# A change to a kernel

A Trainium2 kernel in Tile for eight cores. Each change is traced through the code before it is run; then its result is given, and at the end why.

## The inputs

From the reference program:

~~~python
D_MODEL = 2048
BATCH = 1
SEQ = 256
DEPTH = 1
MIX_W = D_MODEL // 2
M_HEADS = 4
M_DH = MIX_W // M_HEADS
M_CONV = 4
M_CHUNK = 128
DA_HEADS = 8
DA_DH = MIX_W // (2 * DA_HEADS)
SB_HEADS = 8
SB_DH = MIX_W // SB_HEADS
Q_BLOCK = 128
N_BRANCH = 3
D_FF = ((8 * D_MODEL // 3 + 255) // 256) * 256
FF_CONV = 3
N_MOD = 6
EPS = 1e-6
IN_SIZES = (MIX_W, MIX_W, MIX_W, MIX_W, M_HEADS, M_HEADS,
            MIX_W, MIX_W, MIX_W,
            MIX_W, MIX_W, MIX_W,
            D_MODEL, D_MODEL, D_MODEL)
N_IN = sum(IN_SIZES)
kernel_name = "hybrid_mlstm_diffattn_stickbreak_convffn"
_drawn_inputs = setup_float32
def setup_float32(seed: int = 0) -> dict:
    key = jax.random.key(0)
    ks = jax.random.split(key, 24)
    nrm = jax.random.normal
    L, D = DEPTH, D_MODEL
    return {
        "x": nrm(ks[0], (BATCH, SEQ, D), jnp.float32),
        "c": nrm(ks[1], (BATCH, D), jnp.float32),
        "w_ada": nrm(ks[2], (L, D, N_MOD * D), jnp.float32) * (0.5 * D ** -0.5),
        "b_ada": nrm(ks[3], (L, N_MOD * D), jnp.float32) * 0.02,
        "g_mix": 1.0 + 0.02 * nrm(ks[4], (L, D), jnp.float32),
        "g_ffn": 1.0 + 0.02 * nrm(ks[5], (L, D), jnp.float32),
        "w_in": nrm(ks[6], (L, D, N_IN), jnp.float32) * D ** -0.5,
        "b_gate_if": jnp.concatenate([0.1 * nrm(ks[7], (L, M_HEADS), jnp.float32),
                                      3.0 + 0.5 * nrm(ks[8], (L, M_HEADS), jnp.float32)], axis=-1),
        "w_mconv": nrm(ks[9], (L, M_CONV, 2 * MIX_W), jnp.float32) * M_CONV ** -0.5,
        "g_mout": 1.0 + 0.02 * nrm(ks[10], (L, M_HEADS, M_DH), jnp.float32),
        "g_dq": 1.0 + 0.02 * nrm(ks[11], (L, DA_DH), jnp.float32),
        "g_dk": 1.0 + 0.02 * nrm(ks[12], (L, DA_DH), jnp.float32),
        "lam_q1": 0.1 * nrm(ks[13], (L, DA_DH), jnp.float32),
        "lam_k1": 0.1 * nrm(ks[14], (L, DA_DH), jnp.float32),
        "lam_q2": 0.1 * nrm(ks[15], (L, DA_DH), jnp.float32),
        "lam_k2": 0.1 * nrm(ks[16], (L, DA_DH), jnp.float32),
        "g_dsub": 1.0 + 0.02 * nrm(ks[17], (L, 2 * DA_DH), jnp.float32),
        "w_branch": nrm(ks[18], (L, N_BRANCH, MIX_W, D), jnp.float32) * MIX_W ** -0.5,
        "w_out": nrm(ks[19], (L, D, D), jnp.float32) * D ** -0.5,
        "w_up": nrm(ks[20], (L, D, 2 * D_FF), jnp.float32) * D ** -0.5,
        "w_ffconv": nrm(ks[21], (L, FF_CONV, D_FF), jnp.float32) * FF_CONV ** -0.5,
        "w_down": nrm(ks[22], (L, D_FF, D), jnp.float32) * D_FF ** -0.5,
    }
def setup_float32(seed=0):
    import zlib
    import numpy as np
    out = dict(_drawn_inputs(seed))
    spreads = {}
    factors = {'g_mix': 8.0,
     'g_ffn': 8.0,
     'g_mout': 8.0,
     'g_dq': 8.0,
     'g_dk': 8.0,
     'lam_q1': 8.0,
     'lam_k1': 8.0,
     'lam_q2': 8.0,
     'lam_k2': 8.0,
     'g_dsub': 8.0}
    for name, (base, spread) in spreads.items():
        noise = np.random.default_rng([zlib.crc32(name.encode()), seed]).standard_normal(out[name].shape)
        drawn = base * np.exp(spread * noise) if base else spread * noise
        out[name] = __import__('jax').numpy.asarray(drawn.astype(out[name].dtype))
    for name, factor in factors.items():
        out[name] = (out[name] * factor).astype(out[name].dtype)
    return out
def setup_inputs():
    return {k: jnp.asarray(v).astype(jnp.bfloat16) for k, v in setup_float32(0).items()}
~~~

## The kernel

This version passes the check below.

~~~python
from concourse import mybir
import concourse.bass as bass
from concourse.replica_groups import get_hbm_peer
BF = mybir.dt.bfloat16
FH = mybir.dt.float16
F32 = mybir.dt.float32
AF = mybir.ActivationFunctionType
OP = mybir.AluOpType
AX = mybir.AxisListType
EPS = 1e-6
G8 = [list(range(8))]
def input_shard_spec():
    c8 = ("core_a", "core_b", "hbm")
    return {
        "w_branch": (None, None, None, c8),
        "w_out": (None, None, c8),
        "w_down": (None, c8, None),
        "w_ffconv": (None, None, c8),
    }
def kernel(tc, ins, outs):
    nc = tc.nc
    V, S, T, P, SP = nc.vector, nc.scalar, nc.tensor, nc.gpsimd, nc.sync
    out = outs[0][0]
    pid = SP.partition_id()
    pidv = V.partition_id()
    pida = S.partition_id()
    ev = pidv % 2
    pidp = P.partition_id()
    ea = pida % 2
    import contextlib
    with contextlib.ExitStack() as ctx:
        cp = ctx.enter_context(tc.sbuf_pool(name="const", bufs=1))
        ap_ = ctx.enter_context(tc.sbuf_pool(name="act", bufs=1))
        wr = ctx.enter_context(tc.sbuf_pool(name="wring", bufs=21))
        tp = ctx.enter_context(tc.sbuf_pool(name="tmp", bufs=2))
        pz = ctx.enter_context(tc.psum_pool(name="pz", bufs=4))
        pq = ctx.enter_context(tc.psum_pool(name="pq", bufs=4))
        def zt():
            return pz.tile([128, 512], F32, name="z", tag="z")
        def qt(shape=(128, 512), dt=F32):
            return pq.tile(list(shape), dt, name="q", tag="q")
        PIN = tc.keep_in_program_order
        class InOrder:
            def __getattr__(self, name):
                return lambda *a, **kw: PIN(getattr(nc.tensor, name)(*a, **kw))
        T = InOrder()
        loads = []
        after = []
        def load(o, i):
            n = o.shape[-1]
            for f in ((0, n // 2), (n // 2, n)) if n >= 1024 else ((0, n),):
                if n >= 1024:
                    load1(o[:, f[0]:f[1]], i[:, f[0]:f[1]])
                elif len(o.shape) == 3 and (o.shape[1] * n >= 2048 or n == 448):
                    m = o.shape[1] // 2
                    load1(o[:, 0:m, :], i[:, 0:m, :])
                    load1(o[:, m:, :], i[:, m:, :])
                else:
                    load1(o, i)
        def load1(o, i, eng=None):
            d = (eng or SP).dma_start(out=o, in_=i)
            while after:
                tc.add_manual_dep(
                    d.ins, after.pop().ins.name,
                    mybir.DependencyInfo(mybir.DependencyClass.Sync, mybir.DependencyReason.DATA),
                    reason="behind the gather")
            if eng is None:
                if len(loads) >= 12:
                    tc.add_manual_dep(
                        d.ins, loads[-3 if 46 < len(loads) < 74 else -4].ins.name,
                        mybir.DependencyInfo(mybir.DependencyClass.Sync, mybir.DependencyReason.DATA),
                        reason="pace")
                loads.append(d)
            return d
        def wtile(shape=(128, 8, 256)):
            return wr.tile(list(shape), BF, name="w", tag="w")
        class Halves:
            def __init__(self, a, b):
                self.t = (a, b)
            def __getitem__(self, idx):
                p_, k, c = idx
                return self.t[k // 8][p_, k % 8, c]
        w_in = ins["w_in"][0].rearrange("(k p) n -> p k n", p=128)
        w_ada = ins["w_ada"][0].rearrange("(k p) n -> p k n", p=128)
        x = ins["x"][0]
        x_r = cp.tile([128, 512], BF, name="x_r")
        SP.dma_start(out=x_r[:], in_=x[bass.ds(pid * 32, 32), :].rearrange("t (q f) -> q t f", q=4))
        def load_w(src, cols):
            ts = [wtile(), wtile()]
            col0 = 0
            for off, n in cols:
                for kk in range(2):
                    load(ts[kk][:, :, col0:col0 + n], src[:, 8 * kk:8 * kk + 8, bass.ds(off, n)])
                col0 += n
            return Halves(*ts)
        wif_r = cp.tile([128, 2, 8], BF, name="wif_r")
        wa = {}
        wa[1] = load_w(w_ada, [(pid * 256 + 2048, 256)])
        wa[0] = load_w(w_ada, [(pid * 256, 256)])
        rowA = cp.tile([128, 128], BF, name="rowA")
        NB = 48
        rowB = cp.tile([NB, 128], BF, name="rowB")
        P.memset(rowB[:], 0.0)
        R_C, R_GM, R_BA = 0, 16, 32
        R_GF, R_MC, R_FC, R_GO, R_GQ, R_GK, R_GS = 0, 16, 24, 42, 43, 44, 45
        def ld(o, i):
            S.dma_start(out=o, in_=i)
        def ldp(o, i):
            P.dma_start(out=o, in_=i)
        ld(rowA[R_C:R_C + 16, :], ins["c"][0].rearrange("(a b) -> a b", b=128))
        ld(rowA[R_BA:R_BA + 96, :], ins["b_ada"][0].rearrange("(a b) -> a b", b=128))
        ld(rowA[R_GM:R_GM + 16, :], ins["g_mix"][0].rearrange("(a b) -> a b", b=128))
        fc = ins["w_ffconv"][0]
        lamv = cp.tile([128, 4, 64], BF, name="lamv")
        bif = cp.tile([1, 2], BF, name="bif")
        def fcol(n, j, i):
            r = R_FC + 5 * j + i if i < 5 else R_FC + 15 + j
            return vb[0:n, r:r + 1]
        id32 = cp.tile([128, 128], F32, name="id32")
        P.memset(id32[:], 1.0)
        P.affine_select(out=id32[:], in_=id32[:], pattern=[[-1, 128]], compare_op=OP.is_equal, fill=0.0, base=0, channel_multiplier=1)
        idb = cp.tile([128, 128], BF, name="idb")
        V.tensor_copy(idb[:], id32[:])
        idh = cp.tile([128, 128], FH, name="idh")
        V.tensor_copy(idh[:], id32[:])
        mneg = cp.tile([128, 128], BF, name="mneg")
        P.memset(mneg[:], 0.0)
        P.affine_select(out=mneg[:], in_=mneg[:], pattern=[[-1, 128]], compare_op=OP.is_ge, fill=-1e30, base=0, channel_multiplier=1)
        mneg1 = cp.tile([128, 128], BF, name="mneg1")
        P.memset(mneg1[:], 0.0)
        P.affine_select(out=mneg1[:], in_=mneg1[:], pattern=[[-1, 128]], compare_op=OP.is_gt, fill=-1e30, base=0, channel_multiplier=1)
        one32 = cp.tile([128, 256], F32, name="one32")
        P.memset(one32[:], 1.0)
        oneb = cp.tile([128, 128], BF, name="oneb")
        P.memset(oneb[:], 1.0)
        blk = cp.tile([128, 128], F32, name="blk")
        P.memset(blk[:], 0.0)
        P.memset(blk[0:64, 0:64], 1.0)
        P.memset(blk[64:128, 64:128], 1.0)
        mod4 = cp.tile([128, 4, 32], F32, name="mod4")
        V.tensor_reduce(mod4[:, 0, :], id32[:].rearrange("p (a b) -> p b a", b=32), AX.X, OP.add)
        for a in range(1, 4):
            V.tensor_copy(mod4[:, a, :], mod4[:, 0, :])
        epsc = cp.tile([128, 1], F32, name="epsc")
        P.memset(epsc[:], EPS)
        mhalf = cp.tile([128, 2], F32, name="mhalf")
        P.memset(mhalf[:], -0.5)
        def rsq(o, i, scale):
            n = o.shape[-1]
            if n > 2:
                S.activation(o, i, AF.Ln, scale=scale, bias=epsc[:, 0:1])
                S.activation(o, o, AF.Exp, scale=-0.5)
            else:
                V.tensor_scalar(o, i, scale, EPS, OP.mult, OP.add)
                P.tensor_tensor(o, o, mhalf[:, 0:n], OP.pow)
        def silu2(o, e, y):
            S.activation(e, y, AF.Tanh, scale=0.5)
            V.scalar_tensor_tensor(o, e, 1.0, y, OP.add, OP.mult)
        ag_m1 = cp.tile([128, 8, 4], F32, name="ag_m1")
        wif8 = cp.tile([128, 8, 2, 8], BF, name="wif8")
        ag_d = cp.tile([128, 8, 256], FH, name="ag_d")
        ag_s = cp.tile([128, 8, 256], FH, name="ag_s")
        ag_m = [cp.tile([128, 8, 128], FH, name=f"ag_mm{h}") for h in range(2)]
        xTg = cp.tile([128, 8, 16, 32], FH, name="xTg")
        xg2 = xTg[:].bitcast(BF).rearrange("p r k t -> p (r k t)")
        ag_g = [xg2[:, 2048 * h:2048 * h + 2048].rearrange("p (r b f) -> p r b f", r=8, b=2) for h in range(2)]
        dqk = cp.tile([128, 2, 256], FH, name="dqk")
        sqk = cp.tile([128, 2, 256], FH, name="sqk")
        vds = cp.tile([128, 2, 2, 128], FH, name="vds")
        mqk = cp.tile([128, 2, 2, 256], FH, name="mqk")
        vmo = cp.tile([128, 2, 2, 256], FH, name="vmo")
        ag_x = [cp.tile([128, 8, 260], BF, name=f"ag_x{h}") for h in range(2)]
        shared = [t[:] for t in [ag_m1, wif8, ag_d, ag_s, *ag_m, xTg, *ag_x, dqk, sqk, vds, mqk, vmo]]
        cc = ctx.enter_context(tc.collective(replica_groups=G8, shared_outs=shared, sems=22))
        a2a = [t.rearrange("p r b f -> p r (b f)") for t in ag_g]
        fin = [t[:].bitcast(BF) for t in (ag_d, ag_s)]
        sem_i = [0]
        def gather(dst, src, pat, kind="repeat"):
            s = cc.sems[sem_i[0]]
            sem_i[0] += 1
            inc = cc.remote_dma_broadcast_einops(dst, src, remote_sem=s, **{kind: pat})
            trig = cc.last_trigger
            cc.wait_inc(s, inc, acquire=[dst])
            return trig
        def exchange(dst, src):
            s = cc.sems[sem_i[0]]
            sem_i[0] += 1
            n = 0
            for arm in tc.SwitchCoreId(engines=[mybir.EngineType.Pool], n=128):
                e = arm.logical % 2
                nb = get_hbm_peer(arm.pa)
                n = nb.peer_dma_mask.bit_count()
                cc.remote_dma(dst[:, e], src(e), remote_sem=s, pid=nb.peer_pid,
                              routing_id=nb.peer_routing_id, dma_engine_mask=nb.peer_dma_mask)
            cc.wait_inc(s, n, acquire=[dst[:]])
        ss = cp.tile([128, 2], F32, name="ss")
        xh = cp.tile([128, 512], FH, name="xh")
        PIN(V.scalar_tensor_tensor(xh[:], x_r[:], 1.0, x_r[:], OP.mult, OP.mult, accum_out=ss[:, 0:1]))
        pv = qt((128, 128), BF)
        T.transpose(pv[:], rowA[:], idb[:])
        vt = cp.tile([128, 128], F32, name="vt")
        V.tensor_copy(vt[:], pv[:])
        bad = cp.tile([128, 6, 2], F32, name="bad")
        V.tensor_copy(bad[:], vt[:, R_BA:R_BA + 96].rearrange("p (j n) -> p j n", j=6)[:, :, bass.ds(pidv * 2, 2)])
        th = tp.tile([128, 16], F32, name="thc", tag="thc")
        sc_ = cp.tile([128, 16], FH, name="sc_")
        tnh = S.activation(th[:], vt[:, R_C:R_C + 16], AF.Tanh, scale=0.5)
        with tc.issue_after(tnh.ins):
            for r, n in ((R_GQ, "g_dq"), (R_GK, "g_dk")):
                for q in range(2):
                    ld(rowB[r:r + 1, 64 * q:64 * q + 64], ins[n][:, :])
            ld(rowB[R_GS:R_GS + 1, :], ins["g_dsub"][:, :])
            ld(wif_r[:], ins["w_in"][0][bass.ds(pida * 256, 256), 4096:4104].rearrange("(a p) n -> p a n", p=128))
            hid = pida // 2
            ld(rowB[R_MC:R_MC + 8, :],
               ins["w_mconv"][0][:, bass.ds(hid * 256 + ea * 1024, 256)].rearrange("j (a b) -> j a b", b=128))
            ld(bif[:, 0:1], ins["b_gate_if"][:, bass.ds(hid, 1)])
            ld(bif[:, 1:2], ins["b_gate_if"][:, bass.ds(hid + 4, 1)])
            ld(rowB[R_GO:R_GO + 1, :], ins["g_mout"][0].flatten()[bass.ds(pida * 128, 128)].rearrange("(a b) -> a b", b=128))
        V.tensor_scalar(th[:], th[:], 1.0, 0.5, OP.add, OP.mult)
        V.tensor_tensor(sc_[:], th[:], vt[:, R_C:R_C + 16], OP.mult)
        p = qt((128, 1))
        T.matmul(p[:], mod4[:].rearrange("p a b -> p (a b)"), ss[:, 0:1], start=True, stop=True)
        rsq(ss[:, 1:2], p[:], 1.0 / 2048)
        V.tensor_scalar(xh[:], x_r[:], ss[:, 1:2], None, OP.mult)
        p = qt((128, 4, 128), FH)
        for j in range(4):
            T.transpose(p[:, j, :], xh[:, j * 128:(j + 1) * 128], idh[:])
        xts = cp.tile([128, 4, 4, 32], FH, name="xts")
        for q in range(4):
            V.tensor_copy(xts[:, q, :, :], p[:, :, 32 * q:32 * q + 32])
        sendx = gather(xTg[:], xts[:].rearrange("p q j t -> p (q j) t"), "R p k t -> S p R k t")
        def ada(w, ps, j0):
            for b in range(2):
                for k in range(16):
                    T.matmul(ps[:, j0 + b:j0 + b + 1], w[:, k, b * 128:(b + 1) * 128], sc_[:, k:k + 1], start=(k == 0), stop=(k == 15))
        pm = qt((128, 4))
        ada(wa[1], pm, 0)
        ada(wa[0], pm, 2)
        m1 = cp.tile([128, 4], F32, name="m1")
        V.tensor_tensor(m1[:, 0:2], pm[:, 0:2], bad[:, 1, :], OP.add)
        m1op = V.tensor_tensor(m1[:, 2:4], pm[:, 2:4], bad[:, 0, :], OP.add)
        gather(ag_m1[:], m1[:], "R p f -> S p R f")
        with tc.issue_after(cc.last_trigger.ins):
            ldp(rowB[R_GF:R_GF + 16, :], ins["g_ffn"][0].rearrange("(a b) -> a b", b=128))
            ldp(rowB[R_FC:R_FC + 15, :], fc[:, 0:640].rearrange("j (a b) -> j a b", b=128))
            ldp(rowB[R_FC + 15:R_FC + 18, 0:64], fc[:, 640:704])
            for i, n in enumerate(("lam_q1", "lam_k1", "lam_q2", "lam_k2")):
                ldp(lamv[:, i, :], ins[n][0].partition_broadcast(128))
            x_own = cp.tile([128, 2, 256], BF, name="x_own")
            ldp(x_own[:], x[:, bass.ds(pidp * 256, 256)].rearrange("(c p) n -> p c n", p=128))
        a1 = cp.tile([128, 8, 2], F32, name="a1")
        V.scalar_tensor_tensor(a1[:], ag_m1[:, :, 0:2], 1.0, vt[:, R_GM:R_GM + 16].rearrange("p (r b) -> p r b", b=2), OP.add, OP.mult)
        hTs = [ap_.tile([128, 4, 256], FH, name=f"hT{i}", tag=f"b8a{i}") for i in range(4)]
        for k in range(16):
            o = hTs[k // 4][:, k % 4, :].rearrange("p (r t) -> p r t", r=8)
            b = k % 2
            if k % 3 != 2:
                V.tensor_scalar(o, xTg[:, :, k, :], a1[:, k // 2, b:b + 1], ag_m1[:, k // 2, 2 + b:3 + b], OP.mult, OP.add)
            else:
                S.activation(o, xTg[:, :, k, :], AF.Identity, scale=a1[:, k // 2, b:b + 1], bias=ag_m1[:, k // 2, 2 + b:3 + b])
        after.append(m1op)
        gather(wif8[:], wif_r[:], "R p a n -> S p R a n")
        pj, pe_ = pid // 2, pid % 2
        wU = {}
        for u, off, st_ in (("mqk", 0, 1024), ("mvo", 2048, 1024), ("dqk", 4104, 1024), ("sqk", 7176, 1024), ("dsv", 6152, 3072)):
            wU[u] = load_w(w_in, [(pj * 256 + pe_ * st_ + off, 256)])
        wg = [load_w(w_in, [(pid * 256 + 10248 + 2048 * j, 256)]) for j in range(3)]
        wb = []
        wbr = ins["w_branch"][0].rearrange("j (k p) n -> p j k n", p=128)
        for j in (1, 0, 2):
            t = wtile()
            load(t[:], wbr[:, j, :, :])
            wb.append(t)
        wov = ins["w_out"][0].rearrange("(k p) n -> p k n", p=128)
        wo_t = [wtile(), wtile()]
        for kk in range(2):
            load(wo_t[kk][:], wov[:, 8 * kk:8 * kk + 8, :])
        wo = Halves(*wo_t)
        for j in (2, 4, 3):
            wa[j] = load_w(w_ada, [(pid * 256 + 2048 * j, 256)])
        w_up = ins["w_up"][0].rearrange("(k p) (g n) -> p k g n", p=128, g=2)
        wup = []
        for g in range(2):
            wup.append(Halves(wtile(), wtile()))
        for kk in range(2):
            for g in range(2):
                load(wup[g].t[kk][:], w_up[:, 8 * kk:8 * kk + 8, g, bass.ds(pid * 704, 256)])
        wur = [[], []]
        for kk in range(4):
            for g in range(2):
                t = wtile((128, 4, 512) if g == 0 else (128, 4, 448))
                load(t[:, :, 0:448], w_up[:, 4 * kk:4 * kk + 4, g, bass.ds(pid * 704 + 256, 448)])
                wur[g].append(t)
        wdn = []
        for q in range(6):
            t = wtile((128, 2048))
            n = 128 if q < 5 else 64
            load(t[0:n, :], ins["w_down"][0][q * 128:q * 128 + n, :])
            wdn.append(t)
        wa[5] = load_w(w_ada, [(pid * 256 + 2048 * 5, 256)])
        def feat_mm(w, apart=True):
            zz = zt()
            for b in range(2):
                if b and apart:
                    zz = zt()
                for k in range(16):
                    T.matmul(zz[:, b * 256:b * 256 + 256], w[:, k, b * 128:(b + 1) * 128], hTs[k // 4][:, k % 4, :], start=(k == 0), stop=(k == 15))
                yield zz
        def tok_mm(w):
            zz = zt()
            for c in range(2):
                for k in range(16):
                    T.matmul(zz[:, c * 256:c * 256 + 256], hTs[k // 4][:, k % 4, c * 128:(c + 1) * 128], w[:, k, :], start=(k == 0), stop=(k == 15))
                yield zz
        def sel(n, m):
            return bass.ds(ev * n, m), bass.ds(n - ev * n, m)
        sc2v = cp.tile([128, 2], F32, name="sc2v")
        V.memset(sc2v[:, 0:1], float(128 ** -0.5))
        V.memset(sc2v[:, 1:2], 1.0)
        esel = cp.tile([128, 2], F32, name="esel")
        V.tensor_copy(esel[:, 1:2], sc2v[:, bass.ds(ev, 1)])
        snd_d = cp.tile([128, 256], FH, name="snd_d")
        snd_s = cp.tile([128, 256], FH, name="snd_s")
        snd_v = cp.tile([128, 2, 128], FH, name="snd_v")
        qd = cp.tile([128, 2, 256], FH, name="qd")
        V.memset(qd[:], 0.0)
        Em = cp.tile([128, 2, 256], F32, name="Em")
        fl = cp.tile([128, 2], F32, name="fl")
        def mlstm_gates():
            pg = qt((128, 2, 2))
            for c in range(2):
                for k in range(16):
                    T.matmul(pg[:, c, :], hTs[k // 4][:, k % 4, c * 128:(c + 1) * 128], wif[:, k, :], start=(k == 0), stop=(k == 15))
            gcol = cp.tile([128, 2, 2], F32, name="gcol")
            V.tensor_copy(gcol[:], pg[:])
            yield
            pr = qt((128, 512))
            for g in range(2):
                for c in range(2):
                    T.matmul(pr[0:1, g * 256 + c * 128:g * 256 + c * 128 + 128], gcol[:, c, g:g + 1], id32[:], start=True, stop=True)
            bif32 = cp.tile([1, 2], F32, name="bif32")
            PIN(V.tensor_copy(bif32[:], bif[:]))
            gr = ap_.tile([1, 8, 256], F32, name="gr", tag="b8b")
            V.tensor_scalar(gr[:, 0, :], pr[0:1, 0:256], bif32[:, 0:1], None, OP.add)
            V.tensor_scalar(gr[:, 1, :], pr[0:1, 256:512], bif32[:, 1:2], None, OP.add)
            S.activation(gr[:, 2, :], gr[:, 1, :], AF.Abs)
            S.activation(gr[:, 2, :], gr[:, 2, :], AF.Exp, scale=-1.0)
            yield
            PIN(S.activation(gr[:, 2, :], gr[:, 2, :], AF.Ln, bias=1.0))
            V.scalar_tensor_tensor(gr[:, 2, :], gr[:, 1, :], 0.0, gr[:, 2, :], OP.min, OP.subtract)
            V.tensor_tensor_scan(gr[:, 3, :], one32[0:1, :], gr[:, 2, :], 0.0, OP.mult, OP.add)
            V.tensor_tensor(gr[:, 4, :], gr[:, 0, :], gr[:, 3, :], OP.subtract)
            V.tensor_tensor_scan(gr[:, 5, :], gr[:, 4, :], gr[:, 4, :], 0.0, OP.max, OP.max)
            V.tensor_scalar(gr[:, 6, :], gr[:, 5, :], -1.0, None, OP.mult)
            V.tensor_tensor(gr[:, 7, :], gr[:, 6, :], gr[:, 3, :], OP.subtract)
            yield
            pb = qt((128, 512))
            T.matmul(pb[:, 0:256], one32[0:1, 0:128], gr[:, 6, :], start=True, stop=True)
            for i, r in enumerate((4, 7)):
                for c in range(2):
                    T.matmul(pb[:, 256 + 2 * i + c:257 + 2 * i + c], gr[:, r, c * 128:(c + 1) * 128], one32[0:1, 0:1], start=True, stop=True)
            gc = cp.tile([128, 4], F32, name="gc")
            V.tensor_copy(gc[:], pb[:, 256:260])
            S.activation(fl[:], gc[:, 2:4], AF.Exp)
            for c in range(2):
                V.tensor_scalar(Em[:, c, c * 128:256], pb[:, c * 128:256], gc[:, c:c + 1], 0.0, OP.add, OP.min)
                S.activation(Em[:, c, c * 128:256], Em[:, c, c * 128:256], AF.Exp)
                P.affine_select(out=Em[:, c, c * 128:c * 128 + 128], in_=Em[:, c, c * 128:c * 128 + 128], pattern=[[1, 128]], compare_op=OP.is_ge, fill=0.0, base=0, channel_multiplier=-1)
        gg = mlstm_gates()
        zm = [zt(), zt()]
        for k in range(16):
            for b in range(2):
                T.matmul(zm[b][:, 0:256], wU["mqk"][:, k, b * 128:(b + 1) * 128], hTs[k // 4][:, k % 4, :], start=(k == 0), stop=(k == 15))
        def conv_m(zz, b):
            y = tp.tile([128, 256], F32, name="y", tag="cv")
            base = R_MC + b
            z0 = zz[:, 0:256]
            PIN(V.tensor_scalar(y[:], z0, vb[:, base + 6:base + 7], None, OP.mult))
            for sft in range(1, 4):
                j = 3 - sft
                V.scalar_tensor_tensor(y[:, sft:256], z0[:, 0:256 - sft], vb[:, base + 2 * j:base + 2 * j + 1], y[:, sft:256], OP.mult, OP.add)
            t_ = tp.tile([128, 256], F32, name="t_", tag="cv2")
            S.activation(t_[:], y[:], AF.Tanh, scale=0.5)
            V.scalar_tensor_tensor(mqk[:, bass.ds(ev, 1), b, :], t_[:], 1.0, y[:], OP.add, OP.mult)
        pv = qt((128, 128), BF)
        T.transpose(pv[:, 0:NB], rowB[:], idb[0:NB, 0:NB])
        vb = cp.tile([128, NB], F32, name="vb")
        PIN(V.tensor_copy(vb[:], pv[:, 0:NB]))
        wif = cp.tile([128, 16, 2], BF, name="wif")
        hv = pidv // 2
        PIN(V.tensor_copy(wif[:, :, 0:1], wif8[:].rearrange("p r a n -> p (r a) n")[:, :, bass.ds(hv, 1)]))
        PIN(V.tensor_copy(wif[:, :, 1:2], wif8[:].rearrange("p r a n -> p (r a) n")[:, :, bass.ds(hv + 4, 1)]))
        for b in range(2):
            conv_m(zm[b], b)
        exchange(mqk, lambda e: mqk[:, e])
        g_o = tok_mm(wU["mvo"])
        zo = next(g_o)
        next(gg, None)
        next(g_o)
        next(gg, None)
        S.copy(vmo[:, bass.ds(ea, 1), :, :].rearrange("p a c n -> p (a c n)"), zo[:])
        exchange(vmo, lambda e: vmo[:, e])
        zd = zt()
        for k in range(16):
            for b in range(2):
                T.matmul(zd[:, b * 256:b * 256 + 256], wU["dqk"][:, k, b * 128:(b + 1) * 128], hTs[k // 4][:, k % 4, :], start=(k + b == 0), stop=(k + b == 16))
        next(gg, None)
        gk8 = cp.tile([128, 2], F32, name="gk8")
        V.tensor_scalar(gk8[:, 0:1], vb[:, R_GQ:R_GQ + 1], 0.125, None, OP.mult)
        V.tensor_copy(gk8[:, 1:2], vb[:, R_GK:R_GK + 1])
        V.tensor_copy(esel[:, 0:1], gk8[:, bass.ds(ev, 1)])
        sqr = tp.tile([128, 512], F32, name="sqr", tag="f2k")
        S.activation(sqr[:], zd[:], AF.Square)
        g_s = feat_mm(wU["sqk"], apart=False)
        zs = next(g_s)
        pr = qt()
        for i in range(2):
            T.matmul(pr[:, 256 * i:256 * i + 256], blk[:], sqr[:, 256 * i:256 * i + 256], start=True, stop=True)
        rsd = tp.tile([128, 512], F32, name="rsd", tag="f2k")
        rsq(rsd[:], pr[:], 1.0 / 64)
        next(gg, None)
        next(g_s)
        own, oth = sel(256, 256)
        sqf = sqk[:].rearrange("p a t -> p (a t)")
        dqf = dqk[:].rearrange("p a t -> p (a t)")
        V.scalar_tensor_tensor(snd_d[:], zd[:, oth], esel[:, 0:1], rsd[:, oth], OP.mult, OP.mult)
        V.scalar_tensor_tensor(dqf[:, own], zd[:, own], esel[:, 0:1], rsd[:, own], OP.mult, OP.mult)
        exchange(dqk, lambda e: snd_d[:])
        V.tensor_scalar(snd_s[:], zs[:, oth], esel[:, 1:2], None, OP.mult)
        V.tensor_scalar(sqf[:, own], zs[:, own], esel[:, 1:2], None, OP.mult)
        exchange(sqk, lambda e: snd_s[:])
        class Ordered:
            def __init__(self, eng):
                self.eng = eng
            def __getattr__(self, name):
                return lambda *a, **kw: PIN(getattr(self.eng, name)(*a, **kw))
        VO, SO, PO = Ordered(V), Ordered(S), Ordered(P)
        def rsq_small(o, i, scale):
            VO.tensor_scalar(o, i, scale, EPS, OP.mult, OP.add)
            PO.tensor_tensor(o, o, mhalf[:, 0:o.shape[-1]], OP.pow)
        def gather_o(dst, src, pat):
            return gather(dst, src, pat)
        lj = tp.tile([128, 2, 64], F32, name="lj", tag="lj")
        ls = cp.tile([128, 4], F32, name="ls")
        for i in range(2):
            VO.scalar_tensor_tensor(lj[:, i, :], lamv[:, 2 * i, :], 1.0, lamv[:, 2 * i + 1, :], OP.mult, OP.mult, accum_out=ls[:, i:i + 1])
        gs8 = cp.tile([128, 1], F32, name="gs8")
        VO.tensor_scalar(gs8[:], vb[:, R_GS:R_GS + 1], 0.8, None, OP.mult)
        sg = cp.tile([128, 3, 2, 256], FH, name="sg")
        def gate_half(j, h, b, zz):
            for k in range(16):
                T.matmul(zz[:, b * 128:b * 128 + 128], wg[j][:, k, b * 128:(b + 1) * 128], hTs[k // 4][:, k % 4, h * 128:(h + 1) * 128],
                         start=(k == 0), stop=(k == 15))
            if b:
                SO.activation(sg[:, j, :, h * 128:h * 128 + 128], zz[:, 0:256].rearrange("p (b f) -> p b f", b=2), AF.Tanh, scale=0.5)
        def gates():
            for j, h in ((0, 0), (1, 0), (2, 0), (0, 1), (1, 1), (2, 1)):
                zz = zt()
                for b in range(2):
                    gate_half(j, h, b, zz)
                    yield
        gt = gates()
        def fill(n):
            for _ in range(n):
                next(gt, None)
        wT = cp.tile([128, 2, 256], FH, name="wT")
        for c in range(2):
            ps = qt((128, 256))
            for b in range(2):
                T.matmul(ps[:, c * 128:256], mqk[:, 1, b, c * 128:(c + 1) * 128], mqk[:, 0, b, c * 128:256], start=(b == 0), stop=(b == 1))
            VO.scalar_tensor_tensor(wT[:, c, c * 128:256], ps[:, c * 128:256], 1.0 / 64, Em[:, c, c * 128:256], OP.mult, OP.mult)
        gmo = cp.tile([128, 2, 128], F32, name="gmo")
        SO.activation(gmo[:], vmo[:, 1, :, bass.ds(ea * 128, 128)], AF.Tanh, scale=0.5)
        SO.activation(ls[:, 2:4], ls[:, 0:2], AF.Exp)
        nlam = cp.tile([128, 1], F32, name="nlam")
        VO.tensor_scalar(gmo[:], gmo[:], 0.5, 0.5, OP.mult, OP.add)
        VO.scalar_tensor_tensor(nlam[:], ls[:, 3:4], -0.2, ls[:, 2:3], OP.add, OP.subtract)
        g_v = tok_mm(wU["dsv"])
        zv = next(g_v)
        omT = cp.tile([128, 256], FH, name="omT")
        hms, pns = [], []
        ms = tp.tile([128, 8], F32, name="ms", tag="ms")
        for c in range(2):
            pn = qt((128, 257))
            for i in range(c + 1):
                T.matmul(pn[:, 0:256], wT[:, i, c * 128:(c + 1) * 128], vmo[:, 0, i, :], start=(i == 0), stop=(i == c))
            for i in range(c + 1):
                T.matmul(pn[:, 256:257], wT[:, i, c * 128:(c + 1) * 128], oneb[:, 0:1], start=(i == 0), stop=(i == c))
            VO.tensor_scalar(ms[:, c:c + 1], pn[:, 256:257], -1.0, fl[:, c:c + 1], OP.mult, OP.max)
            VO.tensor_scalar(ms[:, c:c + 1], pn[:, 256:257], ms[:, c:c + 1], None, OP.max)
            pns.append(pn)
        VO.reciprocal(ms[:, 2:4], ms[:, 0:2])
        VO.tensor_copy(qd[0:64, 0, :], dqk[0:64, 0, :])
        VO.tensor_copy(qd[64:128, 1, :], dqk[64:128, 0, :])
        kd = dqk[:, 1, :]
        psd, sts, pes = [], [], []
        for c in range(2):
            nk = 128 * (c + 1)
            ps = (qt() if c == 0 else zt())[:, 0:2 * nk].rearrange("p (m n) -> p m n", m=2)
            for m in range(2):
                T.matmul(ps[:, m, :], qd[:, m, c * 128:(c + 1) * 128], kd[:, 0:nk], start=True, stop=False)
                T.matmul(ps[:, m, nk - 128:nk], idb[:], mneg[:], start=False, stop=True)
            psd.append(ps)
            sts.append(cp.tile([128, 8], F32, name=f"st{c}"))
        next(g_v)
        VO.tensor_reduce(sts[0][:, 0:2], psd[0], AX.X, OP.max, negate=True)
        VO.tensor_reduce(sts[1][:, 0:2], psd[1], AX.X, OP.max, negate=True)
        def d_exp(c):
            nk = 128 * (c + 1)
            pe = tp.tile([128, 2, 256], F32, name="pe", tag="f2k")
            for m in range(2):
                SO.activation(pe[:, m, 0:nk], psd[c][:, m, :], AF.Exp, bias=sts[c][:, m:m + 1], accum_out=sts[c][:, 2 + m:3 + m])
            pes.append(pe)
        def d_weights(c):
            nk, st, pe = 128 * (c + 1), sts[c], pes[c]
            VO.reciprocal(st[:, 4:6], st[:, 2:4])
            VO.tensor_tensor(st[:, 6:7], st[:, 5:6], nlam[:], OP.mult)
            a0 = tp.tile([128, 256], F32, name="a0", tag="f1k")
            VO.tensor_scalar(a0[:, 0:nk], pe[:, 0, 0:nk], st[:, 4:5], None, OP.mult)
            ah = tp.tile([128, 256], FH, name="ah", tag="ahd")
            VO.scalar_tensor_tensor(ah[:, 0:nk], pe[:, 1, 0:nk], st[:, 6:7], a0[:, 0:nk], OP.mult, OP.add)
            return ah
        d_exp(0)
        d_exp(1)
        for c in range(2):
            jk = tp.tile([128, 256], F32, name="jk2", tag="f1k")
            SO.activation(jk[:], pns[c][:, 0:256], AF.Square, scale=ms[:, 2 + c:3 + c], accum_out=ms[:, 4 + c:5 + c])
        rsq_small(ms[:, 6:8], ms[:, 4:6], 1.0 / 256)
        ahs = [d_weights(0), d_weights(1)]
        pss = qt((128, 384))
        for c in range(2):
            T.matmul(pss[:, 128 * c:128 + 256 * c], sqk[:, 0, c * 128:(c + 1) * 128], sqk[:, 1, 0:128 + 128 * c], start=(c == 0), stop=False)
            T.matmul(pss[:, 256 * c:128 + 256 * c], idb[:], mneg1[:], start=False, stop=(c == 1))
        ab = tp.tile([128, 384], F32, name="ab", tag="f2k")
        SO.activation(ab[:], pss[:], AF.Abs)
        SO.activation(ab[:], ab[:], AF.Exp, scale=-1.0)
        own, oth = sel(128, 128)
        zv3 = zv[:].rearrange("p (c n) -> p c n", c=2)
        SO.copy(snd_v[:], zv3[:, :, bass.ds(128 - ea * 128, 128)])
        SO.copy(vds[:, bass.ds(ea, 1), :, :].rearrange("p a c n -> p (a c) n"), zv3[:, :, bass.ds(ea * 128, 128)])
        exchange(vds, lambda e: snd_v[:])
        SO.activation(ab[:], ab[:], AF.Ln, bias=1.0)
        VO.tensor_tensor(ms[:, 6:8], ms[:, 6:8], ms[:, 2:4], OP.mult)
        for c in range(2):
            hm = tp.tile([128, 128], FH, name="hm", tag="h512m")
            VO.scalar_tensor_tensor(hm[:], pns[c][:, bass.ds(ev * 128, 128)], ms[:, 6 + c:7 + c], gmo[:, c, :], OP.mult, OP.mult)
            hms.append(hm)
        fill(1)
        aTd = cp.tile([128, 3, 128], FH, name="aTd")
        pT = qt((128, 3, 128), FH)
        for c in range(2):
            for i in range(c + 1):
                T.transpose(pT[:, c + i, :], ahs[c][:, 128 * i:128 * i + 128], idh[:])
        VO.tensor_copy(aTd[:], pT[:])
        fill(1)
        for c in range(2):
            pt = qt((128, 128), FH)
            T.transpose(pt[:], hms[c][:], idh[:])
            VO.tensor_scalar(omT[:, c * 128:(c + 1) * 128], pt[:], vb[:, R_GO:R_GO + 1], None, OP.mult)
            gather_o(ag_m[c][:], omT[:, c * 128:(c + 1) * 128], "R p f -> S p R f")
        spl = tp.tile([128, 384], F32, name="spl", tag="spl")
        VO.scalar_tensor_tensor(spl[:], pss[:], 0.0, ab[:], OP.max, OP.add)
        sfx = tp.tile([128, 384], F32, name="sfx", tag="sfx")
        for c in range(2):
            lo, hi = 128 * c, 128 + 256 * c
            VO.tensor_tensor_scan(sfx[:, lo:hi][:, ::-1], one32[:, 0:hi - lo], spl[:, lo:hi][:, ::-1], 0.0, OP.mult, OP.add)
        VO.tensor_tensor(spl[:], pss[:], sfx[:], OP.subtract)
        ahs_ = tp.tile([128, 384], FH, name="ahs", tag="ahs")
        SO.activation(ahs_[:], spl[:], AF.Exp)
        fill(2)
        po = qt((128, 256))
        for c in range(2):
            for i in range(c + 1):
                T.matmul(po[:, c * 128:c * 128 + 128], aTd[:, c + i, :], vds[:, 0, i, :], start=(i == 0), stop=(i == c))
        st = tp.tile([128, 4], F32, name="std", tag="std")
        for c in range(2):
            jk = tp.tile([128, 128], F32, name="jk", tag="f1k")
            SO.activation(jk[:], po[:, c * 128:c * 128 + 128], AF.Square, accum_out=st[:, c:c + 1])
        rsq_small(st[:, 2:4], st[:, 0:2], 1.0 / 128)
        ons = []
        for c in range(2):
            on = tp.tile([128, 128], FH, name="on", tag="h512")
            VO.tensor_scalar(on[:], po[:, c * 128:c * 128 + 128], st[:, 2 + c:3 + c], None, OP.mult)
            ons.append(on)
        fill(2)
        aTs = cp.tile([128, 3, 128], FH, name="aTs")
        pT = qt((128, 3, 128), FH)
        for i in range(3):
            T.transpose(pT[:, i, :], ahs_[:, 128 * i:128 * i + 128], idh[:])
        VO.tensor_copy(aTs[:], pT[:])
        fill(1)
        odT = cp.tile([128, 256], FH, name="odT")
        pt = qt((128, 256), FH)
        for c in range(2):
            T.transpose(pt[:, c * 128:c * 128 + 128], ons[c][:], idh[:])
        VO.tensor_scalar(odT[:], pt[:], gs8[:, 0:1], None, OP.mult)
        gather_o(ag_d[:], odT[:], "R p f -> S p R f")
        osT = cp.tile([128, 256], FH, name="osT")
        po = qt((128, 256))
        T.matmul(po[:, 0:128], vds[:, 1, 0, :], aTs[:, 0, :], start=True, stop=True)
        T.matmul(po[:, 128:256], vds[:, 1, 0, :], aTs[:, 1, :], start=True, stop=False)
        T.matmul(po[:, 128:256], vds[:, 1, 1, :], aTs[:, 2, :], start=False, stop=True)
        SO.copy(osT[:], po[:])
        trig_s = gather_o(ag_s[:], osT[:], "R p f -> S p R f")
        fill(2)
        x1T = cp.tile([128, 2, 256], F32, name="x1T")
        def branch(h):
            hsl = slice(h * 128, (h + 1) * 128)
            mg = tp.tile([128, 2, 128], BF, name="mg", tag="mg")
            acc = tp.tile([128, 3, 2, 128], F32, name="acc", tag="acc", bufs=1)
            for j, (w, src, g) in enumerate(((wb[1], ag_m[h], 0), (wb[0], ag_d, 1), (wb[2], ag_s, 2))):
                py = zt()
                for b in range(2):
                    for k in range(8):
                        rhs = src[:, k, hsl] if j else src[:, k, :]
                        T.matmul(py[:, b * 128:(b + 1) * 128], w[:, k, b * 128:(b + 1) * 128], rhs, start=(k == 0), stop=(k == 7))
                V.scalar_tensor_tensor(acc[:, j], sg[:, g, :, hsl], 1.0, py[:, 0:256].rearrange("p (b f) -> p b f", b=2), OP.add, OP.mult)
                if j == 1:
                    V.tensor_tensor(acc[:, 0], acc[:, 0], acc[:, 1], OP.add)
                if j < 2:
                    yield
            V.tensor_tensor(mg[:], acc[:, 0], acc[:, 2], OP.add)
            gather(ag_g[h], mg[:], "R p b f -> S p R b f")
        for _ in branch(0):
            pass
        fill(3)
        dmy = cp.tile([128, 1], F32, name="dmy")
        SO.activation(dmy[:], epsc[:], AF.Silu)
        xoT = cp.tile([128, 2, 256], F32, name="xoT")
        p = qt((128, 2, 256), BF)
        for b in range(2):
            for c in range(2):
                T.transpose(p[:, b, c * 128:(c + 1) * 128], x_own[:, c, b * 128:(b + 1) * 128], idb[:])
        S.copy(xoT[:], p[:])
        x1o = cp.tile([128, 2, 256], F32, name="x1o")
        m2 = cp.tile([128, 6], F32, name="m2")
        gfo = cp.tile([128, 2], F32, name="gfo")
        V.tensor_copy(gfo[:], vb[:, bass.ds(pidv * 2 + R_GF, 2)])
        pm = qt((128, 4))
        ada(wa[2], pm, 0)
        ada(wa[4], pm, 2)
        V.tensor_tensor(m2[:, 4:6], pm[:, 0:2], bad[:, 2, :], OP.add)
        V.tensor_scalar(m2[:, 4:6], m2[:, 4:6], 0.5, None, OP.mult)
        V.tensor_tensor(m2[:, 0:2], pm[:, 2:4], bad[:, 4, :], OP.add)
        V.scalar_tensor_tensor(m2[:, 0:2], m2[:, 0:2], 1.0, gfo[:], OP.add, OP.mult)
        def out_mm(h, b):
            py = zt()
            for k in range(16):
                T.matmul(py[:, 0:128], wo[:, k, b * 128:(b + 1) * 128], ag_g[h][:, k // 2, k % 2, :], start=(k == 0), stop=(k == 15))
            return py
        def out_x1(h, pys):
            hsl = slice(h * 128, (h + 1) * 128)
            xs = tp.tile([128, 260], BF, name="xs", tag="xs")
            sx = tp.tile([128, 2, 128], BF, name="sx", tag="sx")
            for b in range(2):
                VO.scalar_tensor_tensor(x1T[:, b, hsl], pys[b][:, 0:128], m2[:, 4 + b:5 + b], xoT[:, b, hsl], OP.mult, OP.add)
                S.activation(sx[:, b, :], x1T[:, b, hsl], AF.Square)
            for b in range(2):
                VO.tensor_scalar(xs[:, b * 129:b * 129 + 128], x1T[:, b, hsl], m2[:, b:b + 1], None, OP.mult)
            return xs, sx
        def out_send(h, xs, sx):
            pc = qt((128, 1))
            for b in range(2):
                T.matmul(pc[:], sx[:, b, :], oneb[:, 0:1], start=(b == 0), stop=(b == 1))
            VO.tensor_copy(xs[:, 0:258].rearrange("p (b f) -> p b f", b=2)[:, :, 128], m2[:, 2:4])
            VO.tensor_copy(xs[:, 258:259], pc[:])
            VO.tensor_tensor(xs[:, 259:260], pc[:], xs[:, 258:259], OP.subtract)
            gather(ag_x[h][:], xs[:], "R p f -> S p R f")
        def own_rows(h):
            pt = qt((128, 256))
            for b in range(2):
                T.transpose(pt[:, b * 128:(b + 1) * 128], x1T[:, b, h * 128:(h + 1) * 128], id32[:])
            S.copy(x1o[:, h, :], pt[:])
        gps = [ap_.tile([128, 2, 258], F32, name=f"gp{i}", tag=f"b8a{i}") for i in range(3)]
        for g in gps:
            V.memset(g[:, :, 0:2], 0.0)
        bc = cp.tile([128, 12], F32, name="bc")
        rbs, acts = [], []
        def prep_a(h):
            rc = tp.tile([128, 2], F32, name="rc", tag="rc")
            VO.tensor_reduce(rc[:, 0:1], ag_x[h][:, :, 258:260], AX.XY, OP.add)
            rsq_small(rc[:, 0:1], rc[:, 0:1], 1.0 / 2048)
            dg = tp.tile([128, 128], F32, name="dg", tag="f1k")
            VO.tensor_scalar(dg[:], id32[:], rc[:, 0:1], None, OP.mult)
            acts.append(tp.tile([128, 6, 128], BF, name="actf", tag="actf"))
            return dg
        def prep_b(dg):
            pr = qt((128, 128))
            T.matmul(pr[:], one32[:, 0:128], dg[:], start=True, stop=True)
            rb = tp.tile([128, 128], F32, name="rb", tag="rb")
            VO.tensor_copy(rb[:], pr[:])
            rbs.append(rb)
        def gate(h, i0, pg, ns):
            o = h * 128
            gp = gps[i0 // 2]
            hid = []
            for j, n in enumerate(ns):
                w = 2 if n == 128 else 1
                i = i0 + j
                if h == 0:
                    VO.tensor_copy(bc[:, 2 * i:2 * i + w], pg[j][:, 0:129 * w].rearrange("p (g f) -> p g f", g=w)[:, :, 128])
                hd = tp.tile([128, 2, 128], F32, name="hd", tag="hd", bufs=4)
                VO.tensor_tensor(hd[:, 0:w, :], pg[j][:, 0:129 * w].rearrange("p (g f) -> p g f", g=w)[:, :, 0:128],
                                rbs[h][:].unsqueeze(1).to_broadcast([128, w, 128]), OP.mult)
                S.activation(gp[0:n, j, 2 + o:2 + o + 128], hd[0:n, 0, :], AF.Identity, bias=bc[0:n, 2 * i:2 * i + 1])
                hid.append(hd)
            while late:
                late.pop(0)()
            yield
            for j, n in enumerate(ns):
                i = i0 + j
                cv = tp.tile([128, 128], F32, name="cvf", tag="cvf")
                S.activation(cv[0:n, :], gp[0:n, j, o + 2:o + 130], AF.Copy, scale=fcol(n, 2, i))
                VO.scalar_tensor_tensor(cv[0:n, :], gp[0:n, j, o + 1:o + 129], fcol(n, 1, i), cv[0:n, :], OP.mult, OP.add)
                VO.scalar_tensor_tensor(cv[0:n, :], gp[0:n, j, o:o + 128], fcol(n, 0, i), cv[0:n, :], OP.mult, OP.add)
                sl = tp.tile([128, 128], F32, name="slf", tag="slf")
                S.activation(sl[0:n, :], cv[0:n, :], AF.Silu)
                if n == 128:
                    u, b = hid[j][:, 1, :], bc[:, 2 * i + 1:2 * i + 2]
                else:
                    u, b = hid[j][64:128, 0, :], bc[64:128, 2 * i:2 * i + 1]
                late.append(lambda n=n, i=i, u=u, b=b, sl=sl: VO.scalar_tensor_tensor(acts[h][0:n, i, :], u, b, sl[0:n, :], OP.add, OP.mult))
        def flush():
            while late:
                late.pop(0)()
        late = []
        def up_mm(q, h, pg, ks):
            nw = 129 if h == 0 else 128
            for k in ks:
                if q == 0:
                    lhs = [wup[g][:, k, 128 * i:128 * i + 128] for i in range(2) for g in range(2)]
                elif q == 1:
                    lhs = [wur[g][k // 4][:, k % 4, 128 * i:128 * i + 128] for i in range(2) for g in range(2)]
                else:
                    lhs = [wur[g][k // 4][:, k % 4, 256:384] for g in range(2)] + [wur[0][k // 4][:, k % 4, 384:512]]
                rhs = ag_x[h][:, k // 2, 129 * (k % 2):129 * (k % 2) + nw]
                for n, l in enumerate(lhs):
                    T.matmul(pg[n // 2][:, 129 * (n % 2):129 * (n % 2) + nw], l, rhs, start=(k == 0 and n % 2 == 0),
                             stop=(k == 15 and (n % 2 == 1 or n == len(lhs) - 1)))
        def up_a(q, h):
            pg = [zt(), zt()]
            up_mm(q, h, pg, range(8))
            return pg
        def up_g(q, h, pg):
            g = gate(h, 2 * q, pg, (128, 128) if q < 2 else (128, 64))
            next(g)
            return lambda: next(g, None)
        def up(q, h):
            pg = up_a(q, h)
            up_mm(q, h, pg, range(8, 16))
            up_g(q, h, pg)()
        def down(h, t, p, ss=(0, 4)):
            pd = zt()[:].rearrange("p (s f) -> p s f", s=4)[:, 0:ss[1] - ss[0]]
            for i in range(6):
                nn = 128 if i < 5 else 64
                w = wdn[i][0:nn, 1024 * t:1024 * t + 1024].rearrange("p (s f) -> p s f", s=4)[:, ss[0]:ss[1], 128 * p:128 * p + 128]
                T.matmul(pd, acts[h][0:nn, i, :], w, start=(i == 0), stop=(i == 5))
            return pd
        ybs = []
        def last(h, p0, n):
            src = a2a[h][:, :, p0:p0 + n] if n == 256 else a2p[p0 // 128]
            if h == 0:
                pf = tp.tile([128, 256], F32, name="pf", tag="hd", bufs=4)
                VO.tensor_reduce(pf[:], src.rearrange("p r f -> p f r"), AX.X, OP.add)
            else:
                pf = qt((128, n))
                for r in range(8):
                    T.matmul(pf[:], idb[:], src[:, r, :], start=(r == 0), stop=(r == 7))
            yo = tp.tile([128, 256], F32, name="yo", tag="hd", bufs=4)
            VO.tensor_tensor(yo[:, 0:n], pf[:], g2b[:, p0:p0 + n], OP.mult)
            yb = tp.tile([128, 256], BF, name="yb", tag="yb")
            ybs.append(VO.tensor_tensor(yb[:, 0:n], yo[:, 0:n], x1o[:, h, p0:p0 + n], OP.add))
            dst = fin[h] if n == 256 else fip[p0 // 128]
            gather(dst, yb[:, 0:n], "R p f -> S p R f")
            return lambda: SP.dma_start(out=out[h * 128:(h + 1) * 128, :].rearrange("p (r f) -> p r f", r=8)[:, :, p0:p0 + n], in_=dst)
        br = branch(1)
        o0 = out_x1(0, [out_mm(0, 0), out_mm(0, 1)])
        next(br)
        pm = qt((128, 2))
        ada(wa[3], pm, 0)
        V.tensor_tensor(m2[:, 2:4], pm[:], bad[:, 3, :], OP.add)
        out_send(0, *o0)
        next(br)
        own_rows(0)
        next(br, None)
        dg0 = prep_a(0)
        p00 = up_a(0, 0)
        up_mm(0, 0, p00, range(8, 12))
        prep_b(dg0)
        up_mm(0, 0, p00, range(12, 16))
        pys = [out_mm(1, 0), out_mm(1, 1)]
        g00 = up_g(0, 0, p00)
        o1 = out_x1(1, pys)
        p20, p10 = [qt(), qt()], [zt(), zt()]
        def rest(kk, eng=PO):
            eng.tensor_copy(wur[0][kk][:, :, 448:512], wur[1][kk][:, :, 384:448])
            up_mm(1, 0, p10, range(4 * kk, 4 * kk + 4))
            if kk == 3:
                gs.append(up_g(1, 0, p10))
            up_mm(2, 0, p20, range(4 * kk, 4 * kk + 4))
        gs = []
        out_send(1, *o1)
        own_rows(1)
        rest(0, VO)
        g00()
        with tc.issue_after(cc.last_trigger.ins):
            dg1 = prep_a(1)
        p01 = up_a(0, 1)
        up_mm(0, 1, p01, range(8, 12))
        prep_b(dg1)
        up_mm(0, 1, p01, range(12, 16))
        up_g(0, 1, p01)()
        for kk in range(1, 4):
            rest(kk)
        gs[0]()
        up_g(2, 0, p20)()
        up(1, 1)
        up(2, 1)
        flush()
        copies = [V.tensor_copy, S.copy]
        a2p = [ag_g[1].rearrange("p r b f -> p (r b f)")[:, 1024 * p:1024 * p + 1024].rearrange("p (r f) -> p r f", r=8) for p in range(2)]
        fip = [fin[1].rearrange("p r f -> p (r f)")[:, 1024 * p:1024 * p + 1024].rearrange("p (r f) -> p r f", r=8) for p in range(2)]
        snd = ap_.tile([128, 2048], BF, name="snd", tag="b8b")
        pds = [zt() for n in range(4)]
        for i in range(6):
            nn = 128 if i < 5 else 64
            for n in range(4):
                T.matmul(pds[n][:], acts[0][0:nn, i, :], wdn[i][0:nn, n * 512:(n + 1) * 512], start=(i == 0), stop=(i == 5))
        for n in range(4):
            copies[n % 2](snd[:, n * 512:(n + 1) * 512], pds[n][:])
        gather(a2a[0], snd[:].rearrange("p (s f) -> p s f", s=8), "R p S f -> S p R f", kind="rearrange")
        pg2 = qt((128, 2))
        ada(wa[5], pg2, 0)
        g2c = cp.tile([128, 2], F32, name="g2c")
        V.tensor_tensor(g2c[:], pg2[:], bad[:, 5, :], OP.add)
        g2b = cp.tile([128, 256], F32, name="g2b")
        dgs = []
        for b in range(2):
            dg = tp.tile([128, 128], F32, name="dg", tag="f1k")
            V.tensor_scalar(dg[:], id32[:], g2c[:, b:b + 1], None, OP.mult)
            dgs.append(dg)
        for p in range(2):
            snd = ap_.tile([128, 8, 128], BF, name="snd1", tag=("b8c", "b8b")[p])
            for t in range(2):
                if (p, t) == (1, 1):
                    pd = down(1, t, p, (0, 2))
                    SO.copy(snd[:, 4:6], pd)
                    pd = down(1, t, p, (2, 4))
                    VO.tensor_copy(snd[:, 6:8], pd)
                    continue
                pd = down(1, t, p)
                if (p, t) == (0, 1):
                    SO.copy(snd[:, 4 * t:4 * t + 4], pd)
                else:
                    VO.tensor_copy(snd[:, 4 * t:4 * t + 2], pd[:, 0:2])
                    SO.copy(snd[:, 4 * t + 2:4 * t + 4], pd[:, 2:4])
            gather(a2p[p], snd[:], "R p S f -> S p R f", kind="rearrange")
            if p == 0:
                pg2 = qt((128, 256))
                for b in range(2):
                    T.matmul(pg2[:, b * 128:b * 128 + 128], one32[:, 0:128], dgs[b][:], start=True, stop=True)
                SO.copy(g2b[:], pg2[:])
                store = last(0, 0, 256)
        st0 = last(1, 0, 128)
        d = store()
        tc.add_manual_dep(d.ins, ybs[-1].ins.name,
                          mybir.DependencyInfo(mybir.DependencyClass.Sync, mybir.DependencyReason.DATA), reason="behind the exchange")
        st0()
        last(1, 128, 128)()
~~~

## The check

Each version is built for the chip and then run in the instruction-level simulator with its race detector on. The run must end, and the outputs must be finite and agree with the reference within bounds. A version can fail by a data race, a semaphore race, a deadlock, NaN or inf, wrong values, a read of memory that it has not written, or a refusal by the build. The simulator fills memory that was never written with NaN and refuses most reads of bytes that still belong to an earlier tile. Tile gives a tile its slot at its first write; tiles of one tag take their slots in the order in which the code first writes them, while other ready work may be reordered; a deadlock over slots is found when the kernel is built.

## Change 1, to the kernel above

~~~diff
--- before.py
+++ after.py
@@ -424,11 +424,11 @@
         own, oth = sel(256, 256)
         sqf = sqk[:].rearrange("p a t -> p (a t)")
         dqf = dqk[:].rearrange("p a t -> p (a t)")
-        V.scalar_tensor_tensor(snd_d[:], zd[:, oth], esel[:, 0:1], rsd[:, oth], OP.mult, OP.mult)
-        V.scalar_tensor_tensor(dqf[:, own], zd[:, own], esel[:, 0:1], rsd[:, own], OP.mult, OP.mult)
+        PIN(V.scalar_tensor_tensor(snd_d[:], zd[:, oth], esel[:, 0:1], rsd[:, oth], OP.mult, OP.mult))
+        PIN(V.scalar_tensor_tensor(dqf[:, own], zd[:, own], esel[:, 0:1], rsd[:, own], OP.mult, OP.mult))
         exchange(dqk, lambda e: snd_d[:])
-        V.tensor_scalar(snd_s[:], zs[:, oth], esel[:, 1:2], None, OP.mult)
-        V.tensor_scalar(sqf[:, own], zs[:, own], esel[:, 1:2], None, OP.mult)
+        PIN(V.tensor_scalar(snd_s[:], zs[:, oth], esel[:, 1:2], None, OP.mult))
+        PIN(V.tensor_scalar(sqf[:, own], zs[:, own], esel[:, 1:2], None, OP.mult))
         exchange(sqk, lambda e: snd_s[:])
         class Ordered:
             def __init__(self, eng):
@@ -532,7 +532,7 @@
         for c in range(2):
             T.matmul(pss[:, 128 * c:128 + 256 * c], sqk[:, 0, c * 128:(c + 1) * 128], sqk[:, 1, 0:128 + 128 * c], start=(c == 0), stop=False)
             T.matmul(pss[:, 256 * c:128 + 256 * c], idb[:], mneg1[:], start=False, stop=(c == 1))
-        ab = tp.tile([128, 384], F32, name="ab", tag="f2k")
+        ab = tp.tile([128, 384], F32, name="ab", tag="spl")
         SO.activation(ab[:], pss[:], AF.Abs)
         SO.activation(ab[:], ab[:], AF.Exp, scale=-1.0)
         own, oth = sel(128, 128)
@@ -546,7 +546,7 @@
             hm = tp.tile([128, 128], FH, name="hm", tag="h512m")
             VO.scalar_tensor_tensor(hm[:], pns[c][:, bass.ds(ev * 128, 128)], ms[:, 6 + c:7 + c], gmo[:, c, :], OP.mult, OP.mult)
             hms.append(hm)
-        fill(1)
+        fill(2)
         aTd = cp.tile([128, 3, 128], FH, name="aTd")
         pT = qt((128, 3, 128), FH)
         for c in range(2):
@@ -566,9 +566,7 @@
             lo, hi = 128 * c, 128 + 256 * c
             VO.tensor_tensor_scan(sfx[:, lo:hi][:, ::-1], one32[:, 0:hi - lo], spl[:, lo:hi][:, ::-1], 0.0, OP.mult, OP.add)
         VO.tensor_tensor(spl[:], pss[:], sfx[:], OP.subtract)
-        ahs_ = tp.tile([128, 384], FH, name="ahs", tag="ahs")
-        SO.activation(ahs_[:], spl[:], AF.Exp)
-        fill(2)
+        fill(1)
         po = qt((128, 256))
         for c in range(2):
             for i in range(c + 1):
@@ -583,7 +581,9 @@
             on = tp.tile([128, 128], FH, name="on", tag="h512")
             VO.tensor_scalar(on[:], po[:, c * 128:c * 128 + 128], st[:, 2 + c:3 + c], None, OP.mult)
             ons.append(on)
-        fill(2)
+        ahs_ = tp.tile([128, 384], FH, name="ahs", tag="ahs")
+        SO.activation(ahs_[:], spl[:], AF.Exp)
+        fill(1)
         aTs = cp.tile([128, 3, 128], FH, name="aTs")
         pT = qt((128, 3, 128), FH)
         for i in range(3):
@@ -624,7 +624,7 @@
             gather(ag_g[h], mg[:], "R p b f -> S p R b f")
         for _ in branch(0):
             pass
-        fill(3)
+        fill(4)
         dmy = cp.tile([128, 1], F32, name="dmy")
         SO.activation(dmy[:], epsc[:], AF.Silu)
         xoT = cp.tile([128, 2, 256], F32, name="xoT")
~~~

### Trace

1. Hunks in order.
 - Hunk 1: four Vector ops writing `snd_d`, `dqf[:, own]`, `snd_s` and `sqf[:, own]` are wrapped in `PIN`. They read `zd`, `zs`, `rsd` and `esel`.
 - Hunk 2: `ab` ([128,384] F32, 1536 B) moves from tag "f2k" to tag "spl".
 - Hunk 3: `fill(1)` before `aTd` becomes `fill(2)`.
 - Hunk 4: the `ahs_` allocation and its Exp leave their place after the subtraction; `fill(2)` there becomes `fill(1)`.
 - Hunk 5: the `ahs_` Exp now follows the `ons` loop; `fill(2)` becomes `fill(1)`.
 - Hunk 6: `fill(3)` after `branch(0)` becomes `fill(4)`.
 - No semaphore, index, shape or PSUM tile is added or removed.

2. Pins: can the four pinned Vector ops form a cycle with other pinned work? Earlier pinned Vector ops are the square into `xh`, `vb`, the two `wif` copies, the conv heads `y` and the `bif32` copy. Later ones are all the `VO` calls. `snd_d` needs `zd` (complete on TensorE), `esel[:, 0:1]` (an unpinned copy traced above) and `rsd`. `rsd` comes from `rsq(rsd[:], pr[:], 1.0 / 64)`, two ScalarE ops that need `pr`, which needs `blk` and `sqr`. `snd_s` needs `zs`, finished by the second `next(g_s)`, which is traced before it. Every input is traced before the pinned op, and none depends on a later `VO` op. The chain runs forward in program order.

3. The pin call itself: does it accept an operation with a register-held slice such as `zd[:, oth]`? The kernel already has `PIN(V.tensor_copy(wif[:, :, 0:1], ...[:, :, bass.ds(hv, 1)]))`, and `VO.scalar_tensor_tensor(hm[:], pns[c][:, bass.ds(ev * 128, 128)], ...)` goes through the same wrapper. Operands are unchanged: one tensor input from PSUM (`zd`), the other (`rsd`) in SBUF, so the Trainium skill's PSUM page limit of one PSUM tensor input for VectorE is kept.

4. The exchanges: `exchange(dqk, lambda e: snd_d[:])` sends `snd_d` into the peer's `dqk[:, e]`, while the own half is written by `dqf[:, own]`. The writes stay above the exchange, and the exchange keeps its semaphore index because `sem_i` advances in the same traced order. Pinning only adds edges.

5. Tag "f2k", two slots: the sequence was `sqr`, `rsd`, `pe` 0, `pe` 1, `ab`. It is now `sqr`, `rsd`, `pe` 0, `pe` 1. `pe` 0 takes `sqr`'s slot after the `pr` matmuls read it. `pe` 1 takes `rsd`'s slot after `snd_d` and `dqf` read it; both are now pinned ahead of every `VO` op. The `SO` Exp that writes `pe` 1 waits on those two Vector ops, and they wait on nothing later.

6. Tag "spl", default `bufs=2` of pool `tmp`: first writes in code order are `ab` (the `SO` Abs), then `spl` (`VO.scalar_tensor_tensor(spl[:], pss[:], 0.0, ab[:], ...)`). Is a slot needed while both are taken? `ab` holds slot 0 and `spl` slot 1. Both are live during that one instruction, and two slots suffice. No third tile carries the tag: `sfx` has its own, `ahs_` has "ahs". Slot size was already 1536 B twice, so no space is added. `ab` is written whole, all 384 columns, before the Exp, the Ln and the Vector read. Input and output lie in different slots, so nothing aliases.

7. Fill totals: `gates()` has six (j,h) pairs and two yields each, 12 steps. Before: 1+1+2+2+1+2+3 = 12. After: 2+1+1+1+1+2+4 = 12. The generator therefore reaches its last half in both versions.

8. Which halves land where, by hand:
 - `fill(2)` before `aTd`: (0,0) both halves and its Tanh.
 - `fill(1)` after `aTd`: (1,0) b=0.
 - `fill(1)` after the subtraction: (1,0) b=1 and its Tanh.
 - `fill(1)` after `ahs_`: (2,0) b=0.
 - `fill(1)` after `aTs`: (2,0) b=1 and its Tanh.
 - `fill(2)` after `trig_s`: (0,1).
 
 So 8 steps precede `branch(0)`, which reads `sg[:, g, :, 0:128]` for g = 0, 1, 2. The sixth step wrote the last of these. `fill(4)` then writes (1,1) and (2,1), ahead of `branch(1)`. Is `sg` read unwritten anywhere? The h=1 columns are read only through `branch(1)`, traced later, so each region has its writer first.

9. Gate PSUM: each pair takes one `zt()`; b=0 fills columns 0:128, then b=1 fills 128:256 with its own `start`. The second `start` clears the has_written bits of the bank, not the data, and the first group has finished by then, so its sums stay. The pair (1,0) stays open across the transposes of `hms`, which use `qt()` banks, so no other group falls in that bank.

10. `pz` slots, four: before the fills `zv` and `psd[1]` hold slots. `psd[1]` is released by `d_exp(1)`, `zv` by the `SO.copy` pair into `snd_v` and `vds`, all earlier on `SO`. Two further slots held `zd` and `zs`, whose readers are the pinned Vector ops and `sqr`. The first gate tile therefore has a slot without waiting on anything later. At `branch(0)` no gate tile is open, whereas earlier the pair (1,1) was half done; the pressure drops.

11. Moved `ahs_`: who writes its input? `VO.tensor_tensor(spl[:], pss[:], sfx[:], OP.subtract)` precedes it in trace and is not overwritten afterwards. The first reader of `ahs_` is `T.transpose(pT[:, i, :], ahs_[...], idh[:])`, traced after the new place.

12. ScalarE order after the move: Ln of `ab`, Tanh (0,0), Tanh (1,0), two squares of `po`, Exp into `ahs_`, Tanh (2,0), copy `osT`. The squares need `po`, from TensorE matmuls of `aTd` and `vds`; those wait on the `vds` exchange, whose sends were copied earlier. TensorE order: (0,0), `aTd` transposes, (1,0) b=0, `hms` transposes, (1,0) b=1, `po` matmuls, (2,0) b=0, `aTs` transposes. Does a TensorE item before `po` need `ahs_`? None does; the `aTs` transposes follow both.

13. `pq` slots: the `qt()` sequence `pss`, `pT`, `pt`, `pt`, `po`, `pT` is unchanged. `pss` is released by the Vector subtraction, which needs no `ahs_`, so `po` still gets a bank. The `jk` tiles in "f1k" keep their order behind `a0` and `jk2`.

14. Weighing: the riskiest new access is `ab` sharing a tag with `spl`, closed by `bufs=2` with exactly two tiles. The fill redistribution is closed by the total of 12 and by six steps before `branch(0)`. The arithmetic is identical. The forecast is a pass; the residual risk is the scheduler's handling of the new pins, which the forward dependency order does not support as a fault.

Verdict before the run: it passes the check (chance of passing: 94 in 100).

### Result

The version passed the check.

## Why change 1 passed

A near version read memory that it had not written, or went out of bounds:

~~~text
concourse.bass_interp.WorkerFailure: Worker process crashed during simulation: 1 (exit code 1), 2 (exit code 1), 3 (exit code 1), 4 (exit code 1), 5 (exit code 1), 6 (exit code 1), 7 (exit code 1), 8 (exit code 1)
Worker 1 raised RuntimeError: Attempt to read data for sbuf tensor sg_1259 (id: 126) accessed memory that's uninitialized
(The other workers' errors are in this exception's `raised`, and on stderr.)
~~~

From that version to this one:

~~~diff
--- before.py
+++ after.py
@@ -625,5 +625,5 @@
         for _ in branch(0):
             pass
-        fill(3)
+        fill(4)
         dmy = cp.tile([128, 1], F32, name="dmy")
         SO.activation(dmy[:], epsc[:], AF.Silu)
~~~

The likeliest place to break was the redistribution of the gate work over the `fill` calls. `gates()` runs six (j,h) pairs with two yields each, so 12 steps. The Tanh that writes `sg` runs only in the `b` = 1 step, and nothing drains `gt` afterwards: a missing step is simply never traced. The counts now stand at 2+1+1+1+1+2+4 = 12, against 1+1+2+2+1+2+3 = 12 before.

`branch(0)` reads `sg[:, g, :, hsl]` in columns 0:128, completed by the sixth step; eight steps come first. The last `fill(4)` traces (1,1) and (2,1) before `branch(1)` reads columns 128:256.

The near version has `fill(3)` there, so 11 steps. The twelfth, `b` = 1 of (2,1), is absent, and `sg[:, 2, :, 128:256]` has no writer. The message names `sg_1259` as uninitialized. In the code that slice is read only by the `j` = 2 multiply of `branch(1)`; the message names only the tensor. The rule, that a read needs an earlier write, comes from the message and the printed check.

The other moves hold as well: `ab` and `spl` are the only tiles of tag "spl", with two slots, and `ahs_` is written before its transposes.

On a chip. No chip run of this version is shown, and a pass in the simulator leaves that open.

The trace in hindsight. Step 7 decided the case by counting 12 generator steps in both versions, and step 8 placed each half before its reader: eight steps before `branch(0)`, six needed, four after. The near version's run confirms that the total matters. The pass settles, for the simulator, the doubt left in step 14 about how the scheduler treats the four new pins; step 2 had already shown that their inputs are all traced earlier, and step 5 that the two that read `rsd` wait on nothing later.

To carry over. When calls that advance a work generator are redistributed, recount the total against its yields, and check that each slice's writing step is reached before the code that reads it, since an undrained generator leaves a slice unwritten.
